# A change to a kernel

A Trainium2 kernel in raw Bass. Each change is traced through the code before it is run; then its result is given, and at the end why.

## The inputs

From the reference program:

~~~python
D_MODEL = 1024
BATCH = 1
SEQ = 256
DEPTH = 2
N_CONV_LAYERS = DEPTH // 2
N_MLA_LAYERS = DEPTH - N_CONV_LAYERS
CONV_WIDTH = 3
V_HEAD_DIM = 128
N_HEADS = D_MODEL // V_HEAD_DIM
QK_NOPE_DIM = 128
QK_ROPE_DIM = 64
KV_LORA_RANK = D_MODEL // 4
Q_LORA_RANK = 3 * D_MODEL // 8
D_FF = -(-8 * D_MODEL // (3 * 256)) * 256
ROPE_THETA = 10000.0
RMS_EPS = 1e-6
Q_BLOCK = 128
DEPTH_2 = 1
EPS = 1e-6
GRID_W = 64
D_MIX = D_MODEL
GLA_HEADS = 4
GLA_DK = 64
GLA_DV = 128
GLA_KEY_WIDTH = GLA_HEADS * GLA_DK
GLA_WIDTH = GLA_HEADS * GLA_DV
GLA_GATE_RANK = 16
GLA_GATE_NORM = 16.0
GLA_CHUNK = 64
ATT_HEADS = 8
ATT_KV_HEADS = 2
ATT_HEAD_DIM = 64
ATT_WIDTH = ATT_HEADS * ATT_HEAD_DIM
ATT_KV_WIDTH = ATT_KV_HEADS * ATT_HEAD_DIM
N_GROUPS = 8
EXPERTS_PER_GROUP = 8
N_EXPERTS = N_GROUPS * EXPERTS_PER_GROUP
TOP_K = 2
D_EXPERT = 512
MOE_BLOCK = 128
D_IN = 2336
_drawn_inputs = setup_inputs
def setup_inputs(seed=0):
    out = dict(first_inputs(seed))
    for name, value in second_inputs(seed + 1).items():
        if name != "x":
            out[name + "_2"] = value
    return out
def setup_inputs(seed=0):
    import zlib
    import numpy as np
    out = dict(_drawn_inputs(seed))
    spreads = {}
    factors = {'conv_ffn_norm_g': 3.571,
     'kv_norm_g': 6.471,
     'kv_latent_norm_g': 5.748,
     'mla_norm_g': 8.0,
     'mla_q_norm_g': 8.0,
     'mla_ffn_norm_g': 3.34,
     'gla_up_fwd_bias_2': 3.766,
     'gla_up_bwd_bias_2': 4.036,
     'gla_out_gain_2': 4.461,
     'q_norm_gain_2': 3.543,
     'k_norm_gain_2': 4.444,
     'att_out_gain_2': 4.831,
     'norm2_gain_2': 2.947,
     'b_group_2': 8.0,
     'b_expert_2': 7.219,
     'final_gain_2': 2.826}
    for name, (base, spread) in spreads.items():
        noise = np.random.default_rng([zlib.crc32(name.encode()), seed]).standard_normal(out[name].shape)
        drawn = base * np.exp(spread * noise) if base else spread * noise
        out[name] = __import__('jax').numpy.asarray(drawn.astype(out[name].dtype))
    for name, factor in factors.items():
        out[name] = (out[name] * factor).astype(out[name].dtype)
    return out
~~~

## The kernel

This version passes the check below. Parts that the changes do not touch are left out, as marked.

~~~python
import concourse.bass as bass
from concourse import mybir
import numpy as np
F32 = mybir.dt.float32
F32R = mybir.dt.float32r
I32 = mybir.dt.int32
U32 = mybir.dt.uint32
ALU = mybir.AluOpType
ACT = mybir.ActivationFunctionType
AX = mybir.AxisListType.X
P = 128
T = 256
TT = T // P
D = 1024
KD = D // P
EPS = 1e-6
DFF = 2816
JC = D // 256
# ... lines 19 to 27 left out
AH, AKV, AD = 8, 2, 64
NG, EPG = 8, 8
NE = NG * EPG
DE = 512
CAP = 32
QUAD = P // CAP
# ... lines 34 to 73 left out
        at, n = CONST[name]
# ... lines 75 to 87 left out
    for tt in range(TT):
# ... lines 89 to 91 left out
        at = CONST["ax_cos"][0] + 32 * tt
        c[:, at:at + 32] = np.cos(ang)
        at = CONST["ax_sin"][0] + 32 * tt
# ... lines 95 to 99 left out
def program(nc, a, consts_d, out):
    sems, chained = {}, {}
    def s(name):
        name = chained.get(name, name)
        if name not in sems:
            sems[name] = nc.alloc_semaphore(name)
        return sems[name]
    stages = {}
    for kind, runs in (
            ("acc", [(t, 2) for t in ("cv", "ffn1", "mla", "ffn2", "mix")]),
            ("ssq", [("cv", 2), ("ffn1", 2), ("mla", 2), ("latq", 1), ("latkv", 1), ("ffn2", 2), ("end1", 2), ("n1", 2), ("g", 1), ("a", 1),
                     ("n2", 2), ("end", 2)]),
            ("mean", [("cv", 2), ("ffn1", 1), ("mla", 1), ("latq", 1), ("latkv", 1), ("ffn2", 1), ("end1", 1), ("n1", 1), ("qkn", 1), ("g", 1),
                      ("a", 1), ("n2", 1), ("end", 2)]),
            ("rstd", [("cv", 2), ("ffn1", 1), ("mla", 1), ("latq", 1), ("latkv", 1), ("ffn2", 1), ("end1", 1), ("n1", 1), ("qkn", 1), ("g", 1),
                      ("a", 1), ("n2", 1), ("end", 2)]),
            ("xn", [("cv", 2)]),
            ("T", [("cv", 4), ("ffn1", 4), ("mla", 4), ("ffn2", 4), ("n1", 4), ("n2", 4)]),
            ("hi", [("cvx", 4), ("ffn1x", 4), ("mlaq", 4), ("mlax", 4), ("cq", 2), ("cl", 1), ("ffn2x", 4), ("n1x", 4), ("og", 2),
                    ("mo", 2)]),
            ("lo", [("cvx", 4), ("ffn1x", 4), ("mlaq", 4), ("mlax", 4), ("cq", 2), ("cl", 1), ("ffn2x", 4), ("n1x", 4), ("og", 2),
# ... lines 121 to 134 left out
    def mark(name, n):
        sem, base = stages.get(name, (name, 0))
        return s(sem), base + n
# ... lines 138 to 147 left out
    h = sb("h", [P, TT, D])
    x_slots = sb("x_slots", [P, 4, UNIT])
    at = nc.lookup_mloc(x_slots).addr
# ... lines 151 to 155 left out
    small = sb("small", [P, 256])
    WORK = 14336
    work = sb("work", [P, WORK])
    ps = nc.alloc_psum_tensor("ps", [P, 8, 512], F32)
    def const(name):
        at, n = CONST[name]
        return cst[:, at:at + n]
    ident = const("ident")
    def col(name, i=0):
        return pcol[:, ROWS[name] + i:ROWS[name] + i + 1]
    def wk(at, n):
        assert at + n <= WORK
        return work[:, at:at + n]
    def bank(b, n=512, at=0):
        return ps[:, b, at:at + n]
    def num(u, i=None):
        return u if i is None else i * RAW + u
    def load(sp, u, unit, i=None):
        src, n = unit
        if u >= RAW:
            sp.wait_ge(s("raw_read"), num(u - RAW + 1, i))
        sp.dma_start(raw[:, u % RAW, 0:n], src).then_inc(s(f"raw_full{u % RAW}"), 16)
    def split_hi(act, u, n, i=None):
# ... lines 179 to 182 left out
        act.activation(w_split[:, u % SPLIT, 0, 0:n], raw[:, u % RAW, 0:n], ACT.Copy).then_inc(s("hi_done"), 1)
# ... lines 184 to 189 left out
        at = slice(n * half, n * half + n)
        dve.wait_ge(s("hi_done"), u + 1)
        return dve.tensor_tensor(w_split[:, u % SPLIT, 1, at], raw[:, u % RAW, at], w_split[:, u % SPLIT, 0, at].bitcast(F32), ALU.subtract)
    def first_hi(act):
        half = UNIT // 2
        act.wait_ge(s("first_half"), 16)
        act.activation(w_split[:, 0, 0, 0:half], raw[:, 0, 0:half], ACT.Copy).then_inc(s("first_hi"), 1)
        act.wait_ge(s("raw_full0"), 16)
        act.activation(w_split[:, 0, 0, half:UNIT], raw[:, 0, half:UNIT], ACT.Copy).then_inc(s("hi_done"), 1)
    def first_lo(dve):
        half = UNIT // 2
# ... lines 201 to 234 left out
    def by_token(pe, u, outs, x, chunks, k, c, n, first, last_unit, cols=None, i=None, between=None, ready=None, tiles=range(TT)):
        unit_ready(pe, u, i)
        hi, lo = weights(u, k, c)
        for tt in tiles:
            for part in range(len(outs[tt])):
                for q, ch in enumerate(chunks):
                    if ready is not None and tt == 0 and part == 0 and q % 2 == 0:
                        pe.wait_ge(*mark(ready, ch // 2 + 1))
                    cs = slice(part * n, part * n + n) if cols is None else cols
                    last = passes(pe, outs[tt][part], x[0][:, ch, tt * P:(tt + 1) * P], x[1][:, ch, tt * P:(tt + 1) * P],
# ... lines 245 to 256 left out
        for tt in range(TT):
# ... lines 258 to 301 left out
    SQ = (2048, 8448)
    def square(act, tag, q, tt):
# ... lines 304 to 307 left out
        act.activation(wk(SQ[tag == "n2"], D), x, ACT.Square, accum_out=small[:, tt:tt + 1]).then_inc(s("all_ssq"), 1)
    def norm_act(act, tag, after):
        for tt in range(TT):
            act.wait_ge(*after(tt))
            square(act, tag, tt, tt)
    def tile_rstd_pool(pool, tag, q, tt):
        pool.wait_ge(*mark(f"{tag}_mean", q + 1))
        pool.tensor_tensor(small[:, 4 + tt:5 + tt], small[:, 2 + tt:3 + tt], const("half")[:, 0:1], ALU.pow).then_inc(s("all_rstd"), 1)
    def norm_pool(pool, tag):
        for tt in range(TT):
            tile_rstd_pool(pool, tag, tt, tt)
    def tile_rstd_dve(dve, tag, q, tt):
        dve.wait_ge(*mark(f"{tag}_ssq", q + 1))
        dve.tensor_scalar(small[:, 2 + tt:3 + tt], small[:, tt:tt + 1], 1.0 / D, EPS, ALU.mult, ALU.add).then_inc(s("all_mean"), 1)
        dve.wait_ge(*mark(f"{tag}_rstd", q + 1))
    def normed_rows(dve, tt):
        dve.tensor_scalar(wk(XN + tt * D, D), h[:, tt, :], small[:, 4 + tt:5 + tt], None, ALU.mult).then_inc(s("all_xn"), 1)
    def norm_dve(dve, tag):
        for tt in range(TT):
# ... lines 327 to 329 left out
        for tt in range(TT):
# ... lines 331 to 349 left out
    def add_sums(dve, units_done, prev, split=None):
        for q in range(3):
# ... lines 352 to 361 left out
            dve.tensor_tensor(h[:, tt, at:at + n], h[:, tt, at:at + n], src, ALU.add).then_inc(s("all_h"), 1)
    def both_rstd_dve(dve, tag):
        dve.wait_ge(*mark(f"{tag}_ssq", 2))
        dve.tensor_scalar(small[:, 2:4], small[:, 0:2], 1.0 / D, EPS, ALU.mult, ALU.add).then_inc(s("all_mean"), 1)
        dve.wait_ge(*mark(f"{tag}_rstd", 1))
    def both_rstd_pool(pool, tag, at=4):
        pool.wait_ge(*mark(f"{tag}_mean", 1))
        pool.tensor_tensor(small[:, at:at + 2], small[:, 2:4], const("half")[:, 0:1].broadcast_to([P, 2]), ALU.pow).then_inc(s("all_rstd"), 1)
# ... lines 370 to 372 left out
        for tt in range(TT):
# ... lines 374 to 377 left out
        for tt in range(TT):
# ... lines 379 to 412 left out
    def parameter_columns(pe, part, b):
# ... lines 414 to 418 left out
        pe.transpose(bank(b, n), work[0:n, ROW_AT + P * part:ROW_AT + P * part + P], ident[0:n, 0:n]).then_inc(s("pcol_T"), 1)
# ... lines 420 to 453 left out
        last = by_token(pe, u, ACC, (aT_hi[:, j % 2], aT_lo[:, j % 2]), [0, 1], 2, D, 512, False, j == JC - 1,
                        between=first_rows(pe, "cv", "ffn1") if j == JC - 1 else None)
        last.then_inc(s("used"), 1)
    def conv_act(act):
# ... lines 458 to 463 left out
        for j in range(JC):
# ... lines 465 to 474 left out
            act.activation(wk(CV, 512), bank(conv_bank(j, 0)), ACT.Copy).then_inc(s("cv_c"), 1)
# ... lines 476 to 547 left out
        prev, after = (("cv", "mla"), ("mla", "n1"))[n - 1]
# ... lines 549 to 638 left out
    def rstd_dve(dve, tag, groups, at, n):
        for first, count, width in groups:
            last = dve.tensor_scalar(small[:, at + first - groups[0][0]:at + first - groups[0][0] + count],
                                     small[:, first:first + count], 1.0 / width, EPS, ALU.mult, ALU.add)
        last.then_inc(s("all_mean"), 1)
        dve.wait_ge(*mark(f"{tag}_rstd", 1))
    def rstd_pool(pool, tag, at, n):
        pool.wait_ge(*mark(f"{tag}_mean", 1))
        pool.tensor_tensor(small[:, at + n:at + 2 * n], small[:, at:at + n],
                           const("half")[:, 0:1].broadcast_to([P, n]), ALU.pow).then_inc(s("all_rstd"), 1)
# ... lines 649 to 654 left out
    SCALE = (NOPE + ROPE) ** -0.5
    cos_p = lambda tt: wk(ROT + 32 * tt, 32)
    sin_p = lambda tt: wk(ROT + 64 + 32 * tt, 32)
    def rope_tables_dve(dve):
# ... lines 659 to 663 left out
        for tt in range(TT):
# ... lines 665 to 675 left out
        dve.tensor_scalar(ang, ang, -1.0, float(np.pi / 2), ALU.mult, ALU.add).then_inc(s("angles"), 1)
# ... lines 677 to 796 left out
        for tt in range(TT):
# ... lines 798 to 829 left out
    def mla_act(act):
# ... lines 831 to 836 left out
        def latent_squares(units, b, n, at):
# ... lines 838 to 841 left out
            last.then_inc(s("all_ssq"), 1)
# ... lines 843 to 851 left out
        def queries_read(unit, q, b):
            act.wait_ge(s("used"), unit + 1)
            act.activation(wk(QN + 512 * q, 512), bank(b), ACT.Copy).then_inc(s("qn_read"), 1)
        def keys_read(q, b):
            act.wait_ge(s("keys"), q + 1)
            act.activation(wk(KN + 1024 * q, 1024), ps[:, b:b + 2, :].rearrange("p b n -> p (b n)"), ACT.Copy).then_inc(s("kn_read"), 1)
        def rotated_read(half, b):
            act.wait_ge(s("qpe_T"), half + 1)
            act.activation(wk(QPT + 512 * half, 512), bank(b), ACT.Copy).then_inc(s("qpt"), 1)
        def head(t):
            if t < HEADS:
# ... lines 863 to 866 left out
                for tt, (c0, n) in enumerate(((0, P), (P, T))):
                    last = act.activation(wk(PB + 384 * (t % 2) + c0, n), wk(SM + 384 * (t % 2) + c0, n), ACT.Exp,
                                          bias=small[:, m + 2 + tt:m + 3 + tt], scale=SCALE, accum_out=small[:, m + 4 + tt:m + 5 + tt])
                last.then_inc(s("exps"), 1)
            if 1 <= t <= HEADS:
# ... lines 872 to 875 left out
                act.activation(wk(PT + 384 * (v % 2), 384), bank(2, 384), ACT.Copy).then_inc(s("pt_read"), 1)
            if t >= 2:
                v = t - 2
                act.wait_ge(s("att"), v + 1)
                act.activation(xT_hi[:, v, :], bank(3, T, T * (v % 2)), ACT.Copy).then_inc(s("at_hi"), 1)
# ... lines 881 to 884 left out
        act.activation(wk(KPT, T), bank(3, T), ACT.Copy).then_inc(s("kpt"), 1)
# ... lines 886 to 908 left out
    def mla_dve(dve):
# ... lines 910 to 918 left out
        for tt in range(TT):
# ... lines 920 to 927 left out
        for tt in range(TT):
# ... lines 929 to 933 left out
        for tt in range(TT):
# ... lines 935 to 947 left out
        def head(t):
            if t < HEADS:
# ... lines 950 to 954 left out
                dve.tensor_tensor(sm, bank(t % 2, 384), const("causal"), ALU.add).then_inc(s("sc_read"), 1)
# ... lines 956 to 996 left out
    def end1_dve(dve):
# ... lines 998 to 1001 left out
        dve.tensor_scalar(small[:, 2:4], small[:, 0:2], 1.0 / D, EPS, ALU.mult, ALU.add).then_inc(s("all_mean"), 1)
        for tt in range(TT):
            dve.tensor_tensor(h[:, tt, :], h[:, tt, :], wk(GROW, D), ALU.mult).then_inc(s("gained"), 1)
# ... lines 1005 to 1008 left out
        dve.tensor_scalar(small[:, 22:24], small[:, 20:22], 1.0 / D, EPS, ALU.mult, ALU.add).then_inc(s("all_mean"), 1)
        for tt in range(TT):
# ... lines 1011 to 1014 left out
    def end1_act(act):
# ... lines 1016 to 1019 left out
        for tt in range(TT):
            act.wait_ge(s("gained"), tt + 1)
            act.activation(wk(D * tt, D), h[:, tt, :], ACT.Square, accum_out=small[:, 6 + tt:7 + tt]).then_inc(s("all_ssq"), 1)
    def end1_pool(pool):
        both_rstd_pool(pool, "end1")
        pool.wait_ge(*mark("n1_mean", 1))
        pool.tensor_tensor(small[:, 24:26], small[:, 22:24], const("half")[:, 0:1].broadcast_to([P, 2]), ALU.pow).then_inc(s("all_rstd"), 1)
# ... lines 1027 to 1075 left out
        for tt in range(TT):
# ... lines 1077 to 1120 left out
        for tt in range(TT):
# ... lines 1122 to 1149 left out
    def win_act(act):
# ... lines 1151 to 1155 left out
        for tt in range(TT):
# ... lines 1157 to 1171 left out
        act_step(act, act.activation(blk(5), blk(3), ACT.Exp, scale=-1.0))
        act.activation(blk(3), blk(5), ACT.Ln, bias=1.0).then_inc(s("softplus"), 1)
# ... lines 1174 to 1176 left out
        for tt in range(TT):
# ... lines 1178 to 1183 left out
        act.activation(wk(KT, T), bank(2, T), ACT.Copy).then_inc(s("akt"), 1)
        act.wait_ge(*mark("d1d3", 1))
        act.activation(blk(4), blk(2), ACT.Exp).then_inc(s("e"), 1)
        act.activation(blk(6), blk(2), ACT.Exp, scale=-1.0).then_inc(s("e"), 1)
# ... lines 1188 to 1191 left out
        for tt in range(TT):
# ... lines 1193 to 1196 left out
    def qk_squares_dve(dve):
        parts = [(A[5], 0, 1024), (A[6], 1024, 256)]
        dve.wait_ge(*mark("qk_read", 1))
        for at, first, n in parts:
# ... lines 1201 to 1203 left out
        for at, first, n in parts:
# ... lines 1205 to 1207 left out
        dve.tensor_scalar(small[:, 170:190], small[:, 88:108], 1.0 / AD, EPS, ALU.mult, ALU.add).then_inc(s("all_mean"), 1)
# ... lines 1209 to 1230 left out
        for tt in range(TT):
# ... lines 1232 to 1236 left out
        for tt in range(TT):
# ... lines 1238 to 1343 left out
        for tt in range(TT):
# ... lines 1345 to 1355 left out
    def gqa_pe(pe):
# ... lines 1357 to 1399 left out
        def w_out(q):
            by_token(pe, U_WOUT + q, ACC, xT, [2 * q, 2 * q + 1], 2, D, 512, q == 0, q == 3,
                     between=first_rows(pe, "mix", "n2") if q == 3 else None).then_inc(s("used"), 1)
# ... lines 1403 to 1415 left out
    def gqa_act(act):
        for t in range(AH + 1):
            if t < AH:
# ... lines 1419 to 1422 left out
                for tt in range(TT):
                    last = act.activation(xw(PB2 + 512 * (t % 2) + T * tt, T), bank(t % 2, T, T * tt), ACT.Exp,
                                          bias=small[:, m + tt:m + tt + 1], scale=AD ** -0.5,
                                          accum_out=small[:, m + 2 + tt:m + 3 + tt])
                last.then_inc(s("aexps"), 1)
            if t >= 1:
# ... lines 1429 to 1432 left out
                act.activation(xw(PT2 + 512 * (v % 2), 512), bank(P_BANK), ACT.Copy).then_inc(s("apt_read"), 1)
            if t == 1:
                act.wait_ge(*mark("kl_T", 1))
                act.activation(blk(6), ps[:, 4:6, :].rearrange("p b n -> p (b n)"), ACT.Copy).then_inc(s("klt"), 1)
                ahead_hi(act, U_WIN + 8)
            if t == 3:
                act.wait_ge(*mark("past", 1))
                act.activation(blk(0), ps[:, 6:8, :].rearrange("p b n -> p (b n)"), ACT.Copy).then_inc(s("past_read"), 1)
            if t == 4:
                act.wait_ge(*mark("osum", 1))
                for q in range(8):
                    last = act.activation(wk(A[2] + P * q, P), wk(OSUM + P * q, P), ACT.Square, accum_out=small[:, 64 + q:65 + q])
                last.then_inc(s("all_ssq"), 1)
# ... lines 1446 to 1449 left out
        for tt in range(TT):
            last = act.activation(wk(A[2] + 512 * tt, 512), xw(OA + 512 * tt, 512), ACT.Square, accum_out=small[:, 164 + tt:165 + tt])
        last.then_inc(s("all_ssq"), 1)
        operand_act(act, "mo", "on_T", [(ON_BANK, 2), (ON_BANK + 1, 2)], lambda k: col("att_out", k), xT, first=4)
    def gqa_dve(dve):
        def weighted(half):
            dve.wait_ge(s("aatt"), 4 * half + 4)
            sums = small[:, 128 + 16 * half:144 + 16 * half].rearrange("p (h c) -> p h c", c=4)[:, :, 2:4]
            inv = small[:, 112 + 8 * half:120 + 8 * half].rearrange("p (h c) -> p h c", c=2)
            dve_step(dve, dve.reciprocal(inv, sums))
# ... lines 1460 to 1464 left out
        for t in range(AH):
# ... lines 1466 to 1479 left out
            if t == 5:
                weighted(0)
                dve.wait_ge(*mark("g_ssq", 1))
                dve.tensor_scalar(small[:, 72:80], small[:, 64:72], 1.0 / DV, EPS, ALU.mult, ALU.add).then_inc(s("all_mean"), 1)
# ... lines 1484 to 1494 left out
        for tt in range(TT):
# ... lines 1496 to 1500 left out
    ONE = 7584
    AA, GATE, RANK, TMP = 7840, 7968, 8096, 8240
    TSEL = 7168
    GU, SI, AT, YS, ST = 8448, 8704, 8832, 9088, 9600
    N2 = 248
    BLK = D // QUAD
    xstat = [wk(XSTAT + 1024 * b, 1024).rearrange("p (k m) -> p k m", m=P) for b in range(3)]
    astat = [wk(AT + 128 * b, 128).rearrange("p (c j m) -> p c j m", c=2, m=CAP) for b in range(2)]
    RANK_BANK, COUNT_BANK = 3, 2
    def sums(tt):
        return ps[:, 4:8, BLK * tt:BLK * tt + BLK]
    def by_part(x):
        return x.rearrange("p (j n) -> p j n", j=QUAD)
    def residual(pe, parts):
        for j in parts:
            for tt in range(TT):
                pe.matmul(bank(4 + j, BLK, BLK * tt), ident, h[:, tt, BLK * j:BLK * j + BLK], start=tt == 0, stop=True, skip_group_check=True)
    def router_pe(pe):
        other_rows(pe, "mix", "n2")
        for tt in range(TT):
            for k in range(KD):
                if tt == 0 and k % 2 == 0:
# ... lines 1523 to 1532 left out
        pe.matmul(bank(RANK_BANK, NE), const("before"), a0, start=True, stop=True, skip_group_check=True)
        pe.matmul(bank(RANK_BANK, NE, NE), const("ones"), a0, start=True, stop=False, skip_group_check=True)
        pe.matmul(bank(RANK_BANK, NE, NE), const("before"), a1, start=False, stop=True, skip_group_check=True).then_inc(s("ranks"), 1)
        pe.matmul(bank(COUNT_BANK, NE), const("ones"), a0, start=True, stop=False, skip_group_check=True)
        pe.matmul(bank(COUNT_BANK, NE), const("ones"), a1, start=False, stop=True, skip_group_check=True).then_inc(s("ranks"), 1)
        keep_busy(pe, 6, 1)
    def router_act(act):
        squares_act(act, "mix", "n2", 0)
        for b in (0, 2):
            act.wait_ge(*mark("n2_T", b + 1))
            for q in range(2):
                last = act.activation(wk(XT2 + 512 * b + T * q, T), bank(b, T, T * q), ACT.Copy, scale=col("norm2", 2 * b + q))
            last.then_inc(s("xt2_act"), 1)
        squares_act(act, "mix", "n2", 1)
        act.wait_ge(s("gmax"), 1)
        for tt in range(TT):
            m = 40 * tt
            act.activation(wk(TMP + 16 * tt, NG), wk(LG + 72 * tt, NG), ACT.Exp, bias=small[:, m + 8:m + 9],
                           accum_out=small[:, m + 9:m + 10]).then_inc(s("gsum"), 1)
        act.wait_ge(s("vdiff"), 1)
        for tt in range(TT):
            m = 40 * tt
            act.activation(small[:, m + 31:m + 32], small[:, m + 30:m + 31], ACT.Exp).then_inc(s("vexp"), 1)
    def router_dve(dve):
# ... lines 1557 to 1562 left out
        both_rstd_dve(dve, "n2")
        dve.wait_ge(s("rlogits"), 1)
        iota = const("iota")
# ... lines 1566 to 1574 left out
        each(lambda tt: dve.scalar_tensor_tensor(lg[:, tt, :], bank(4 + tt, NG + NE), small[:, N2 + tt:N2 + tt + 1], rowp[:, 128:200],
                                                 ALU.mult, ALU.add))
# ... lines 1577 to 1582 left out
        for tt in tiles:
# ... lines 1584 to 1586 left out
        dve_step(dve, dve.tensor_reduce(el, wk(EM, 128).rearrange("p (j g) -> p j g", g=NG), AX, ALU.add))
# ... lines 1588 to 1590 left out
        dve_step(dve, dve.scalar_tensor_tensor(by_tile(28, 2), by_tile(24).broadcast_to([P, TT, 2]), float(EPG), by_tile(26, 2),
                                               ALU.mult, ALU.add))
# ... lines 1593 to 1596 left out
        dve.tensor_tensor(chosen.rearrange("p (t n) -> p t n", t=TT), ones[:, :, 0, :], ones[:, :, 1, :], ALU.add)\
# ... lines 1598 to 1601 left out
        dve_step(dve, dve.scalar_tensor_tensor(wk(RANK, 128), bank(RANK_BANK, 128), 1.0, chosen, ALU.add, ALU.mult))
    def by_tile(at, n=1):
        return small[:, 0:80].rearrange("p (t c) -> p t c", c=40)[:, :, at:at + n]
    def choices_dve(dve):
        dve.wait_ge(s("gsum"), 2)
        dve.wait_ge(s("vexp"), 2)
        dve_step(dve, dve.tensor_scalar(by_tile(32), by_tile(31), 1.0, None, ALU.add))
# ... lines 1609 to 1612 left out
        for tt in range(TT):
            last = dve.tensor_scalar(wk(GATE + NE * tt, NE), wk(ONE + 128 * tt, NE), by_tile(36)[:, tt, :], None, ALU.mult)
        dve_step(dve, last)
        for tt in range(TT):
            last = dve.scalar_tensor_tensor(wk(GATE + NE * tt, NE), wk(ONE + 128 * tt + NE, NE), by_tile(37)[:, tt, :],
                                            wk(GATE + NE * tt, NE), ALU.mult, ALU.add)
# ... lines 1619 to 1625 left out
        dve_step(dve, dve.tensor_reduce(small[:, 140:141], small[:, 131:131 + more], AX, ALU.add))
        dve_step(dve, dve.tensor_scalar(small[:, 141:142], small[:, 140:141], 1.0, None, ALU.add))
        dve.tensor_copy(rounds_i[:, :], small[:, 141:142]).then_inc(s("rounds"), 1)
# ... lines 1629 to 1631 left out
    def rounds(eng, one_round):
        n = one_round(0)
        with eng.If(n > 1):
            with eng.Fori(1, n) as r:
                one_round(r)
        return n
    QUADS = NE // QUAD
    FIRST_STEP, LOOP = 2, 20
    LOOPS = (NE - FIRST_STEP) // LOOP
    DOUBLES = 3 * NE
# ... lines 1642 to 1647 left out
    assert LOOP_DOUBLES % SLOTS == 0 and LOOP % QUAD == 0 and LOOP // QUAD == 5
    assert LOOPS * LOOP + FIRST_STEP == NE - 2
    def expert_loop(eng, r, step):
        with eng.Fori(0, LOOPS) as i:
            for q in range(FIRST_STEP, FIRST_STEP + LOOP):
                step(i * LOOP + q, r * NE + i * LOOP + q, r * QUADS + i * (LOOP // QUAD) + q // QUAD, q, True, (r, i))
    def one_step(step, r, e, more):
        i = LOOPS if e >= FIRST_STEP else 0
        step(e, r * NE + e, r * QUADS + e // QUAD, e - i * LOOP, more, (r, i))
# ... lines 1657 to 1669 left out
        at = RAW + 2 * ((U_WOUT + 1 + k - 6) % SPLIT)
# ... lines 1671 to 1673 left out
    def turn_of(at, d):
        r, i = at
        k = place(d)
        return r * len(range(k, DOUBLES - 1, SLOTS)) + i * (LOOP_DOUBLES // SLOTS) + ((d if d < KEPT else d - 1) // SLOTS + 1)
    def doubles_before(at, d):
        r, i = at
        return r * DOUBLES + i * LOOP_DOUBLES + d
    def moe_sp(sp):
        def first_free(k):
            if k in (0, 1, 5):
                sp.wait_ge(s("raw_read"), U_MOE - RAW + 2 * (0, 1, 5).index(k) + 2)
            elif k in (2, 3):
                sp.wait_ge(*mark("osum", 1))
            elif k == 4:
                sp.wait_ge(*mark("on_T", 2))
            else:
                sp.wait_ge(s("used"), U_WOUT + 2 + k - 6 if k < 9 else U_MOE)
        def whole(d, at):
            sp.dma_start(slot_of(d), a["moe_units"][bass.ds(at, 1)].rearrange("a p (u n) -> p (a u) n", u=2))\
                .then_inc(s("moe_kept") if d == KEPT else landed(d), 16)
        def one_round(r):
            if not isinstance(r, int):
                sp.wait_ge(s("combined"), r + 1)
            if isinstance(r, int):
                whole(KEPT, KEPT)
            for k in range(SLOTS):
                if isinstance(r, int):
                    first_free(k)
                whole(k if k < KEPT else k + 1, k if k < KEPT else k + 1)
            for k in range(SLOTS):
                sp.wait_ge(s("moe_read"), r * DOUBLES + (k + 1 if k < KEPT else k + 2))
                whole(SLOTS + k + 1, SLOTS + k + 1)
            with sp.Fori(2, (DOUBLES - 1) // SLOTS) as i:
                for k in range(SLOTS):
                    sp.wait_ge(s("moe_read"), r * DOUBLES + i * SLOTS + (k - SLOTS + 2))
                    whole(SLOTS + k + 1, i * SLOTS + (k + 1))
            sp.wait_ge(s("moe_read"), r * DOUBLES + (DOUBLES - 1 - SLOTS + 1))
            for half, sem in ((0, landed(DOUBLES - 1)), (1, s("moe_last"))):
                sp.dma_start(slot_of(DOUBLES - 1)[:, half, :], a["moe_units"][DOUBLES - 1, :, UNIT * half:UNIT * half + UNIT]).then_inc(sem, 16)
            if isinstance(r, int):
                sp.wait_ge(s("rounds"), 1)
                return round_count(sp)
        rounds(sp, one_round)
    def moe_pe(pe):
        pe.sem_inc(s("combined"), 1)
# ... lines 1719 to 1724 left out
        def up_like(at, d, b, x, lane, half):
            w = double(at, d).rearrange("p u (k s c) -> p (u k) s c", k=2, s=2)
            for k in range(4):
                for j in range(QUAD):
                    last = pe.matmul(ps[CAP * j:CAP * j + CAP, b, 0:BLK], x[:, 4 * half + k, CAP * lane:CAP * lane + CAP],
                                     w[:, k, j // 2, BLK * (j % 2):BLK * (j % 2) + BLK], start=half == k == 0, stop=half == 1 and k == 3,
                                     skip_group_check=True)
            last.then_inc(s("moe_read"), 1)
        def down_part(w, ks, b, par):
            for k in ks:
                for j in range(QUAD):
                    last = pe.matmul(ps[CAP * j:CAP * j + CAP, b, 0:BLK], astat[par][:, k % 2, k // 2, :], w[:, k, BLK * j:BLK * j + BLK],
                                     start=k == 0, stop=k == 3, skip_group_check=True)
            return last
        def down(at, d, b, par):
            w = double(at, d).rearrange("p u (k c) -> p (u k) c", k=2)
            down_part(w, range(4), b, par).then_inc(s("moe_read"), 1)
# ... lines 1742 to 1755 left out
                last = pe.transpose(bank(b, P, 2 * P + P * tt), wk(TSEL + 256 * par + P * tt, P), ident)
            last.then_inc(s("gu_T"), 1)
        def combine(par, final=False):
            for tt in range(TT):
                for j in range(QUAD):
                    rows = slice(CAP * j, CAP * j + CAP)
# ... lines 1762 to 1769 stand in the diff
            if lane == 0:
                pe.wait_ge(s("xa"), quad + 1)
            up_like(at, d, par, x, lane, 0)
            pe.wait_ge(s("y_out"), E)
            turn(E - 1, 1 - par, T_BANK)
            if q >= FIRST_STEP:
# ... lines 1776 to 1785 left out
        def one_round(r):
            g, quad = r * NE, r * QUADS
            gather(quad, 0, X_BANK)
            gather(quad, 1, 1)
            pe.wait_ge(s("xa"), quad + 1)
            up_like((r, 0), 0, 0, xstat[0], 0, 0)
            pe.wait_ge(s("xd"), quad + 1)
            up_like((r, 0), 1, 0, xstat[0], 0, 1)
            one_step(step, r, 1, True)
            expert_loop(pe, r, step)
            n = None
            if isinstance(r, int):
                pe.wait_ge(s("rounds"), 1)
                n = round_count(pe)
            one_step(step, r, NE - 2, False)
            at, q = (r, LOOPS), NE - 1 - LOOPS * LOOP
            d = 3 * q - 1
            x = x_buffer(q // QUAD)
            up_like(at, d, 1, x, QUAD - 1, 0)
            pe.wait_ge(s("y_out"), g + (NE - 1))
            turn(g + (NE - 2), 0, T_BANK)
            combine(1)
            up_like(at, d + 1, 1, x, QUAD - 1, 1)
            pe.wait_ge(s("a_mul"), g + (NE - 1))
            turn(g + (NE - 1), 1, X_BANK)
            down(at, d + 2, T_BANK, 0)
            pe.wait_ge(s("a_mul"), g + NE)
            w = double(at, d + 3).rearrange("p u (k c) -> p (u k) c", k=2)
            down_part(w, range(2), 0, 1)
            pe.wait_ge(s("y_out"), g + NE)
            combine(0)
            pe.wait_ge(s("moe_last"), r * 16 + 16)
            down_part(w, range(2, 4), 0, 1).then_inc(s("moe_read"), 1)
            pe.wait_ge(s("y_out"), g + (NE + 1))
            combine(1, True)
            return n
        rounds(pe, one_round)
    def moe_act(act):
        act.activation(small[:, 250:251], cst[:, 0:1], ACT.Silu)
        act.sem_inc(s("y_out"), 1)
        def x_half(quad, buf):
            act.wait_ge(s("x_first"), quad + 1)
            for k in range(4):
                last = act.activation(buf[:, k, :], bank(X_BANK, P, P * k), ACT.Copy, scale=col("norm2", k))
            last.then_inc(s("xa"), 1)
        def gu_out(at, d, par):
            act.wait_ge(s("moe_read"), doubles_before(at, d + 2))
            act.activation(wk(GU, BLK), bank(par, BLK), ACT.Copy).then_inc(s("gu_read"), 1)
        def turned(E, par, b):
            act.wait_ge(s("gu_T"), E + 1)
            act.activation(wk(ST + 256 * par, 256), bank(b, 256, 256), ACT.Copy)
            act.activation(wk(SI, 128).rearrange("p (c j m) -> p c j m", c=2, j=2),
                           bank(b, 256).rearrange("p (c s j m) -> p c s j m", c=2, s=2, j=2)[:, :, 0, :, :], ACT.Silu).then_inc(s("si"), 1)
        def y_out(at, d, par, b):
            act.wait_ge(s("moe_read"), doubles_before(at, d + 1))
            act.activation(wk(YS + BLK * par, BLK), bank(b, BLK), ACT.Copy).then_inc(s("y_out"), 1)
        def step(e, E, quad, q, more, at):
            d, par, lane = 3 * q - 1, q % 2, q % QUAD
            turned(E - 1, 1 - par, T_BANK)
            gu_out(at, d, par)
            if more and lane == 2:
                x_half(quad + 1, x_buffer(q // QUAD + 1))
            y_out(at, d + 2, 1 - par, T_BANK)
        def one_round(r):
            g = r * NE
            x_half(r * QUADS, xstat[0])
            gu_out((r, 0), 0, 0)
            one_step(step, r, 1, True)
            expert_loop(act, r, step)
            n = None
            if isinstance(r, int):
                act.wait_ge(s("rounds"), 1)
                n = round_count(act)
            one_step(step, r, NE - 2, False)
            at, q = (r, LOOPS), NE - 1 - LOOPS * LOOP
            d = 3 * q - 1
            turned(g + (NE - 2), 0, T_BANK)
# ... lines 1863 to 1871 stand in the diff
            if isinstance(e, int):
                return wk(at + NE * tt + e, n)
            return work[:, bass.ds(e + (at + NE * tt), n)]
        def select(e, quad):
            for tt in range(TT):
                chosen = dve.tensor_tensor(sel[:, tt, :].rearrange("p (j m) -> p j m", j=QUAD),
                                           const("iota")[:, None, 1:CAP + 1].broadcast_to([P, QUAD, CAP]),
                                           column(RANK, e, tt, QUAD)[:, :, None].broadcast_to([P, QUAD, CAP]), ALU.is_equal)
# ... lines 1880 to 1884 left out
        def places(e, par):
            for tt in range(TT):
                last = dve.tensor_scalar(wk(TSEL + 256 * par + P * tt, P).rearrange("p (j m) -> p j m", j=QUAD),
                                         const("iota")[:, None, 1:CAP + 1].broadcast_to([P, QUAD, CAP]), column(RANK, e, tt), column(GATE, e, tt),
# ... lines 1889 to 1898 left out
        def step(e, E, quad, q, more, at):
            par, lane = q % 2, q % QUAD
# ... lines 1901 to 1904 left out
            if more and lane == 3:
                x_half(quad + 1, x_buffer(q // QUAD + 1), X_BANK)
        def one_round(r):
            g, quad = r * NE, r * QUADS
            select(0, quad)
            x_half(quad, xstat[0], 1)
            if isinstance(r, int):
                choices_dve(dve)
            places(0, 0)
            one_step(step, r, 1, True)
            expert_loop(dve, r, step)
            n = None
            if isinstance(r, int):
                dve.wait_ge(s("rounds"), 1)
                n = round_count(dve)
            one_step(step, r, NE - 2, False)
            a_mul(g + (NE - 2), 0, T_BANK)
            places(NE - 1, 1)
            a_mul(g + (NE - 1), 1, X_BANK)
# ... lines 1924 to 1947 stand in the diff
    rowp = sb("rowp", [P, 2 * AD + NG + NE])
    pos_i = sb("pos_i", [P, TT], I32)
    top_i = sb("top_i", [P, 32], U32)
    frow_at = nc.lookup_mloc(rb).addr
    spare = sb("spare", [P, (frow_at + 4 * D - nc.lookup_mloc(top_i).addr - 128) // 4])
    frow = nc.alloc_sbuf_tensor_at("frow", [P, D], F32, offset=frow_at)
    with nc.Block() as block:
# ... lines 1955 to 1963 left out
        def _(sp):
            for tt in range(TT):
                sp.dma_start(h[:, tt, :], a["x"][0, P * tt:P * tt + P, :]).then_inc(s(f"h_loaded{tt}"), 16)
            first, half = conv_unit(CONV_ORDER[0], 0)[0], UNIT // 2
            sp.dma_start(raw[:, 0, 0:half], first[:, 0:half]).then_inc(s("first_half"), 16)
            sp.dma_start(raw[:, 0, half:UNIT], first[:, half:UNIT]).then_inc(s("raw_full0"), 16)
            sp.dma_start(cst[:, N_EYE:NCONST], consts_d[:, N_EYE:NCONST]).then_inc(s("consts_loaded"), 16)
            for j in range(JC):
                u = conv_first_unit(j)
                for q in range(1 if j == 0 else 0, 3):
                    load(sp, u + q, conv_unit(CONV_ORDER[q], j))
                if j:
                    load(sp, u + 3, conv_unit(3, j - 1))
            load(sp, U_CONV + N_CONV - 1, conv_unit(3, JC - 1))
            for base, n, units, first in ((U_FFN1, 1, mla_units, U_MLA), (U_FFN2, 2, win_units + wout_units, U_WIN)):
                for q in range(2):
                    load(sp, base + q, ffn_unit(n, q, 0))
                with sp.Fori(0, (JF - 1) // 2) as i:
                    for q in range(2):
                        j = i * 2 + (1 + q)
                        load(sp, base + 2 + 3 * q, ffn_unit(n, 0, j), i)
                        load(sp, base + 3 + 3 * q, ffn_unit(n, 1, j), i)
                        load(sp, base + 4 + 3 * q, ffn_unit(n, 2, i * 2 + q), i)
                load(sp, base + N_FFN - 1, ffn_unit(n, 2, JF - 1))
# ... lines 1988 to 1997 stand in the diff
            pool.wait_ge(s("ident_loaded"), 16)
            norm_pool(pool, "cv")
            pool.wait_ge(s("consts_loaded"), 16)
            load_rows(pool, OTHER_ROWS)
            with nc.allow_non_contiguous_dma(reason="256 words"):
                pool.dma_start(pos_i[:, :], a["positions"][0].rearrange("(t p) -> p t", p=P)).then_inc(s("params"), 16)
# ... lines 2004 to 2016 left out
            pool.dma_start(wk(GROW, D), a["final_norm_g"][None, :].broadcast_to([P, D])).then_inc(s("grow"), 16)
# ... lines 2018 to 2025 left out
            both_rstd_pool(pool, "n2", N2)
            pool.wait_ge(s("choices"), 1)
            pool.dma_start(frow[:, :], a["final_gain_2"][None, :].broadcast_to([P, D])).then_inc(s("rows_loaded"), 16)
# ... lines 2029 to 2042 left out
        def _(dve):
            conv_dve(dve)
            ffn_dve(dve, 1, U_FFN1, lambda k: col("ffn1_norm", k), "cv")
            mla_dve(dve)
            ffn_dve(dve, 2, U_FFN2, lambda k: col("ffn2_norm", k), "mla")
# ... lines 2048 to 2055 stand in the diff
            parameter_columns(pe, 0, 7)
            pe.wait_ge(s("zeros"), 1)
            keep_busy(pe, 4, 4)
            conv_pe(pe)
            ffn_pe(pe, 1, U_FFN1)
            mla_pe(pe)
# ... lines 2062 to 2065 left out
def columns(w, starts, width):
    return np.stack([w[:, c:c + width].reshape(-1, P, width).transpose(1, 0, 2).reshape(P, -1) for c in starts])
# ... lines 2068 to 2071 left out
def packed_weights(v):
# ... lines 2073 to 2075 left out
    out["conv_units"] = in_turn(*(columns(w, [kind * D + c for c in every(D, 256)], 256) for kind in range(3)),
                                rows(v["conv_w_out"][0], every(D, 256), 256))
# ... lines 2078 to 2081 left out
    out["dq_units"] = rows(v["mla_w_dq"][0], every(D, 512), 512)
    out["dkv_units"] = rows(v["w_dkv"], every(D, 512), 512)
    out["uq_units"] = columns(v["mla_w_uq"][0], every(1536, 384), 384)
    out["ukv_units"] = columns(v["w_ukv"], every(2048, 1024), 1024)
    out["wo_units"] = rows(v["mla_w_o"][0], every(D, 256), 256)
# ... lines 2087 to 2089 left out
    out["wout_units"] = rows(v["w_out_2"][0], every(D, 256), 256)
    up = np.stack([v[name][0].reshape(NE, 4, 2, P, DE).transpose(0, 1, 3, 2, 4) for name in ("w_gate_2", "w_up_2")], axis=4)
    up = up.reshape(NE, 2, 2, P, UNIT).transpose(0, 1, 3, 2, 4).reshape(NE, 2, P, 2 * UNIT)
    down = v["w_down_2"][0].reshape(NE, 4, P, D).transpose(0, 2, 1, 3).reshape(NE, P, 2 * UNIT)
# ... lines 2094 to 2106 left out
def kernel(**inputs):
# ... lines 2108 to 2119 left out
    out = nc.dram_tensor("out_0", (1, T, D), F32, kind="ExternalOutput").ap()
# ... lines 2121 to 2123 left out
~~~

## The check

Each version is built for the chip and then run in the instruction-level simulator with its race detector on. The run must end, and the outputs must be finite and agree with the reference within bounds. A version can fail by a data race, a semaphore race, a deadlock, NaN or inf, wrong values, a read of memory that it has not written, or a refusal by the build. The simulator fills memory that was never written with NaN and refuses most reads of bytes that still belong to an earlier tile.

## Change 1, to the kernel above

~~~diff
--- before.py
+++ after.py
@@ -1762,8 +1762,8 @@
                     at = ST + 256 * par + P * tt
                     last = pe.matmul(bank(4 + j, BLK, BLK * tt), work[rows, at:at + P], work[rows, YS + BLK * par:YS + BLK * par + BLK],
                                      start=False, stop=True, skip_group_check=True)
-            if final:
-                last.then_inc(s("combined"), 1)
+                if final:
+                    last.then_inc(s(("tile_sums", "combined")[tt]), 1)
         def step(e, E, quad, q, more, at):
             d, par, lane = 3 * q - 1, q % 2, q % QUAD
             x = x_buffer(q // QUAD)
@@ -1863,9 +1863,17 @@
             gu_out(at, d, 1)
             turned(g + (NE - 1), 1, X_BANK)
             y_out(at, d + 2, 0, T_BANK)
-            y_out(at, d + 3, 1, 0)
             return n
-        return rounds(act, one_round)
+        def last_out(done):
+            act.wait_ge(s("moe_read"), done * DOUBLES)
+            act.activation(wk(YS + BLK, BLK), bank(0, BLK), ACT.Copy).then_inc(s("y_out"), 1)
+        n = one_round(0)
+        with act.If(n > 1):
+            with act.Fori(1, n) as r:
+                last_out(r)
+                one_round(r)
+        last_out(n)
+        return n
     def moe_dve(dve):
         gain2 = pcol[:, ROWS["norm2"] + 4:ROWS["norm2"] + 8]
         def column(at, e, tt, n=1):
@@ -1924,24 +1932,32 @@
             dve.tensor_scalar(wk(RANK, 2 * NE), wk(RANK, 2 * NE), -float(CAP), None, ALU.add).then_inc(s("next_ranks"), 1)
             dve.wait_ge(s("next_ranks"), r + 1)
             return n
-        rounds(dve, one_round)
+        return rounds(dve, one_round)
+    HALF = D // 2
     def end_act(act, n):
-        act.wait_ge(s("combined"), n + 1)
-        for tt in range(TT):
+        for tt in range(TT):
+            act.wait_ge(s(("tile_sums", "combined")[tt]), n + tt)
             act.activation(by_part(wk(SQ[0], D)), sums(tt), ACT.Square, scale=1.0 / 32, accum_out=small[:, tt:tt + 1]).then_inc(s("all_ssq"), 1)
             act.wait_ge(*mark("end_ssq", tt + 1))
             act.activation(small[:, 2 + tt:3 + tt], small[:, tt:tt + 1], ACT.Copy, bias=EPS).then_inc(s("all_mean"), 1)
+        act.wait_ge(*mark("end_rstd", TT))
+        act.wait_ge(s("gained_out"), TT)
+        act.activation(h[:, 1, HALF:D], h[:, 1, HALF:D], ACT.Copy, scale=small[:, 5:6]).then_inc(s("result_act"), 1)
+        act.wait_ge(s("result_act"), 1)
+        act.dma_start(out[0, P:T, HALF:D], h[:, 1, HALF:D]).then_inc(s("stored"), 16)
     def end_pool(pool):
         for tt in range(TT):
             pool.wait_ge(*mark("end_mean", tt + 1))
             pool.tensor_tensor(small[:, 4 + tt:5 + tt], small[:, 2 + tt:3 + tt], const("half")[:, 0:1], ALU.pow).then_inc(s("all_rstd"), 1)
-    def end_dve(dve):
+    def end_dve(dve, n):
         dve.wait_ge(s("rows_loaded"), 16)
-        dve.wait_ge(*mark("end_ssq", TT))
-        for tt in range(TT):
+        for tt in range(TT):
+            dve.wait_ge(s(("tile_sums", "combined")[tt]), n + tt)
+            dve.tensor_tensor(by_part(h[:, tt, :]), sums(tt), by_part(frow[:, :]), ALU.mult).then_inc(s("gained_out"), 1)
+        for tt, width in ((0, D), (1, HALF)):
+            dve.wait_ge(s("gained_out"), tt + 1)
             dve.wait_ge(*mark("end_rstd", tt + 1))
-            dve.scalar_tensor_tensor(by_part(h[:, tt, :]), sums(tt), small[:, 4 + tt:5 + tt], by_part(frow[:, :]), ALU.mult, ALU.mult)\
-                .then_inc(s("result"), 1)
+            dve.tensor_scalar(h[:, tt, 0:width], h[:, tt, 0:width], small[:, 4 + tt:5 + tt], None, ALU.mult).then_inc(s("result"), 1)
     rounds_i = sb("rounds_i", [P, 1], I32)
     rb = sb("rb", [P, T])
     up = sb("up", [16, 2, 256])
@@ -1988,10 +2004,10 @@
                 for q, unit in enumerate(units):
                     load(sp, first + q, unit)
             moe_sp(sp)
-            for tt in range(TT):
+            for tt, width in ((0, D), (1, HALF)):
                 sp.wait_ge(s("result"), tt + 1)
-                sp.dma_start(out[0, P * tt:P * tt + P, :], h[:, tt, :]).then_inc(s("stored"), 16)
-            sp.wait_ge(s("stored"), 32)
+                sp.dma_start(out[0, P * tt:P * tt + P, 0:width], h[:, tt, 0:width]).then_inc(s("stored"), 16)
+            sp.wait_ge(s("stored"), 48)
         @block.gpsimd
         def _(pool):
             pool.memset(zeros[:, :].bitcast(F32), 0.0).then_inc(s("zeros"), 1)
@@ -2048,8 +2064,7 @@
             end1_dve(dve)
             win_dve(dve)
             router_dve(dve)
-            moe_dve(dve)
-            end_dve(dve)
+            end_dve(dve, moe_dve(dve))
         @block.tensor
         def _(pe):
             pe.wait_ge(s("ident_loaded"), 16)
~~~

### Trace

1. The hunks, in order.
- `combine`: the final increment moves inside the `tt` loop; tile 0's last matmul increments new `tile_sums`, tile 1's increments `combined`. Banks 4 to 7.
- `moe_act`: `y_out(at, d + 3, 1, 0)` leaves `one_round` and becomes `last_out(done)`, called at the head of the next round and after the loop. It touches `moe_read`, `y_out`, `wk(YS + BLK, BLK)` and bank 0.
- `moe_dve` returns `n`. `end_act` waits per tile, then scales and stores `h[:, 1, 512:1024]` (`gained_out`, `result_act`, `stored`). `end_dve` multiplies `sums(tt)` by `frow` into `h` first and scales by rstd afterwards; its wait on `end_ssq` is removed.
- SP: the stores become widths 1024 and 512, and the last wait is `stored` >= 48.
- The DVE block passes `n` to `end_dve`.

2. Constants. QUAD = 128/32 = 4, BLK = 256, LOOPS = 62 // 20 = 3, DOUBLES = 192, HALF = 512. In the tail q = 63 - 60 = 3 and d = 8. `sums(tt)` is `ps[:, 4:8, BLK * tt:BLK * tt + BLK]`: tile 0 is columns 0:256 and tile 1 columns 256:512 of each of banks 4, 5, 6, 7, on all 128 partitions. The two tiles share every bank.

3. Does `last_out` wait for the same count as the removed call? The old wait was `doubles_before(at, d + 4)` = r*192 + 3*LOOP_DOUBLES + 12. The definition of LOOP_DOUBLES is left out; with d = 3q - 1 and LOOP = 20 a trip covers 60 doubles, which gives r*192 + 192. The new wait is `done * DOUBLES` with done = r + 1, the same number: 192 for n = 1, 192 then 384 for n = 2. The destination `wk(YS + BLK, BLK)` and source `bank(0, BLK)` equal par = 1, b = 0.

4. Does the move change ScalarE's order? It was the last instruction of a round; it is now the first of the next trip or follows the `If`. The sequence `y_out(d + 2)`, last copy, `x_half` of the next round is unchanged. With n = 1 the `If` is skipped and `last_out(1)` runs once, so `y_out` reaches 1 + 64 = 65, which `pe.wait_ge(s("y_out"), g + (NE + 1))` asks for at g = 0.

5. Semaphore counts. `pe.sem_inc(s("combined"), 1)` seeds 1, and each round's `combine(1, True)` adds one, so it ends at n + 1, matching the wait n + tt at tt = 1. `tile_sums` starts at 0 and ends at n, matching tt = 0. SP's `sp.wait_ge(s("combined"), r + 1)` still sees the increment from the round's last matmul. Each has one incrementing engine. `gained_out` reaches 2, `result` 2, `result_act` 1, all reachable.

6. `stored`: two SP stores and one ACT store give 3 x 16 = 48, and the only wait is for the full 48. No partial count is waited on. Coverage: rows 0:128 all columns, rows 128:256 columns 0:512 from SP and 512:1024 from ACT, disjoint and complete. A plain copy from the ACT queue has no cast.

7. Final `combine(1, True)` by hand. tt = 0: j = 0..3 write bank 4, 5, 6, 7, columns 0:256; the j = 3 matmul increments `tile_sums`. tt = 1: j = 0..3 write bank 4, 5, 6, 7, columns 256:512, with no wait in front of them; j = 3 increments `combined`. The output `bank(4 + j, ...)` spans 128 partitions, so all four quadrants are written.

8. Can a reader enter banks 4 to 7 while tile 1's matmuls write them? ScalarE runs `last_out(n)`, then `act.wait_ge(s("tile_sums"), n)`, then the Square of `sums(0)`. Its view of TensorE ends at the tile 0, j = 3 matmul. The four tile 1 matmuls come later on TensorE, and nothing makes them wait for ScalarE's read or the read wait for them. VectorE stands the same way: `dve.wait_ge(s("tile_sums"), n)` then `tensor_tensor(... sums(0) ...)`. The columns are disjoint, but the Trainium skill, PSUM — Partial Sum Buffer, states that a TensorE write and another engine's access on one bank and quadrant collide even at disjoint columns, and that the guard must be by bank. Before the change ScalarE waited for `combined` >= n + 1 ahead of either read. The pair write(bank 4..7, 256:512) against read(bank 4..7, 0:256) is now unordered on every schedule.

9. Are ScalarE and VectorE kept apart in those banks? The removed line `dve.wait_ge(*mark("end_ssq", TT))` held VectorE until both Squares had finished. Now both engines are released by the same `tile_sums` value and both read `sums(0)`, the same columns of the same four banks. VectorE's first wait that depends on ScalarE's Squares is `end_rstd` 1, after both of its PSUM reads. The same skill page counts a ScalarE read against a VectorE read on one bank and quadrant as a collision, with wrong data for the readers. The pairing repeats for tile 1 on `combined`, and across tiles: ScalarE on tile 0 against VectorE on tile 1. This is a second unordered bank access.

10. The write to `h`. VectorE overwrites `h[:, 0, :]` after `tile_sums` >= n. TensorE reads `h` in `residual`, whose call is left out. The same page says matmuls start and complete in program order, so a `residual` issued before the final combine is covered by that wait.

11. The scaling chain. VectorE's in-place `tensor_scalar` on tile tt follows `gained_out` >= tt + 1, which closes the same-engine read-after-write, and `end_rstd` tt + 1 covers `small[:, 4 + tt]`. ScalarE's scale of `h[:, 1, 512:1024]` waits for `end_rstd` 2 and `gained_out` 2; VectorE touches only `h[:, 1, 0:512]` then. The ACT store follows `result_act` >= 1. No cycle: rstd depends on ScalarE's mean, which depends only on TensorE.

12. Legality and values. `tensor_tensor` has one PSUM input, shapes [128, 4, 256] on all three operands, fp32. `frow` is covered by `rows_loaded` >= 16. The Copy with a pointer `scale` has the form of the one in `router_act`, an fp32 SBUF column. The result is sums x gain x rstd, only reassociated. The new round-count register use on VectorE adds no memory.

13. Weighing. Counts, coverage and arithmetic hold (steps 3 to 6, 10 to 12). Steps 8 and 9 leave banks 4 to 7 accessed by TensorE, ScalarE and VectorE with no ordering semaphore, independent of schedule. The first met is the read of `sums(0)` after `tile_sums` >= n against tile 1's matmuls and against the other reader. The forecast is a PSUM bank conflict reported as a data race at the end of the last round.

Verdict before the run: it fails with a data race (chance of passing: 14 in 100).

### Result

The version failed with a data race.

~~~text
PsumBankConflict: PSUM bank conflict (core 0): DVE READ(ps) and the earlier PE WRITE(ps) both use PSUM bank 4, partitions 0-31, and nothing orders them: the earlier instruction is PE instruction #8892 and engine DVE is only synchronized with PE instructions through #8891.
Prior Instruction I-9588 :  PE Matmult out=[dt.float32@ps_set+2304:[[4096, 128], [1, 256]]] in=[dt.float32@work_set+9344:[[14336, 32], [1, 256]], dt.float32@work_set+9984:[[14336, 32], [1, 128]]] start_tensor_calc=False stop_tensor_calc=True tile_size=(32, 128) tile_position=(0, 0) 
Current Instruction I-4564 : DVE TensorTensor wait:S[tile_sums]>=R[DVE_tmp_load_rounds_i_3829] out=[dt.float32@h_set:[[2048, 128], [1, 1024]]] in=[dt.float32@ps_set+2048:[[4096, 128], [512, 4], [1, 256]], dt.float32@frow_54_set:[[1024, 128], [1, 1024]]] op=AluOpType.mult  update:S[gained_out]++1
~~~

## Trying a fix

Step 8 found it: PE #8891 is the final `combine`'s tile 0, j = 3 matmul that raises `tile_sums`; #8892 is tile 1's j = 0 write to bank 4, unordered with DVE's `sums(0)` read. Step 9's ScalarE and VectorE reads need ordering too.

~~~diff
--- before.py
+++ after.py
@@ -1763,6 +1763,6 @@
                     last = pe.matmul(bank(4 + j, BLK, BLK * tt), work[rows, at:at + P], work[rows, YS + BLK * par:YS + BLK * par + BLK],
                                      start=False, stop=True, skip_group_check=True)
-                if final:
-                    last.then_inc(s(("tile_sums", "combined")[tt]), 1)
+            if final:
+                last.then_inc(s("combined"), 1)
         def step(e, E, quad, q, more, at):
             d, par, lane = 3 * q - 1, q % 2, q % QUAD
@@ -1936,6 +1936,6 @@
     HALF = D // 2
     def end_act(act, n):
-        for tt in range(TT):
-            act.wait_ge(s(("tile_sums", "combined")[tt]), n + tt)
+        act.wait_ge(s("combined"), n + 1)
+        for tt in range(TT):
             act.activation(by_part(wk(SQ[0], D)), sums(tt), ACT.Square, scale=1.0 / 32, accum_out=small[:, tt:tt + 1]).then_inc(s("all_ssq"), 1)
             act.wait_ge(*mark("end_ssq", tt + 1))
@@ -1952,6 +1952,6 @@
     def end_dve(dve, n):
         dve.wait_ge(s("rows_loaded"), 16)
-        for tt in range(TT):
-            dve.wait_ge(s(("tile_sums", "combined")[tt]), n + tt)
+        dve.wait_ge(*mark("end_ssq", TT))
+        for tt in range(TT):
             dve.tensor_tensor(by_part(h[:, tt, :]), sums(tt), by_part(frow[:, :]), ALU.mult).then_inc(s("gained_out"), 1)
         for tt, width in ((0, D), (1, HALF)):
~~~

ScalarE enters banks 4 to 7 only after `combined` reaches n + 1, and VectorE only after both Squares, so neither bank conflict remains. Gain-first scaling, the moved `last_out` and the split stores stay. `combined` and `end_ssq` keep their old totals, with no cycle. The remaining risk is a fault in the half-row scaling or the ACT store that this conflict hid; steps 6 and 11 support those, so a pass is likely. Chance of passing: 88 in 100.

The patched version passed the check.

The pass confirms the repaired waits and, run together with them, the moved `last_out`, the gain-first scaling and the split stores; the patched version was not run on a chip. The patch cures the fault. It gives up `tile_sums`, so ScalarE waits for both tiles, and the overlap of VectorE's PSUM reads with the Squares. No other printed place needs mending; the argument `n` of `end_dve` is now unused.

## Why change 1 failed

The rule is in the Trainium skill, PSUM — Partial Sum Buffer: two engines that access one bank and quadrant at the same time collide even at disjoint columns, so a chip could raise `PSUM_COLLISION` and hand the reader wrong data. Before the change, `combined` >= n + 1 put all eight matmuls of the final `combine` ahead of ScalarE's reads, and VectorE's wait for `end_ssq` put both Squares ahead of its own.

The trace in hindsight. Steps 7 and 8 decided it, and they hold: tile 1's matmuls against the read released by `tile_sums`. Step 9's ScalarE against VectorE conflict was not reported, because the TensorE pair stopped the run; by the rule it quotes it is likely real, and the patched version closes it with the wait for `end_ssq`, though no run tested that wait alone. Step 3 inferred that a trip covers 60 doubles, and step 10 the place of `residual`, both without the left-out lines. The patched version keeps `last_out` as the change wrote it and passed, which supports steps 3 and 4 for the round count of this input.

To carry over. When a change adds an earlier semaphore to release a PSUM reader before a matmul sequence ends, list the banks that the remaining matmuls write: disjoint columns of the same bank and quadrant give no protection. When a wait between ScalarE and VectorE is removed, check the banks that both read or write in the same way.
